# A change to a kernel

A Trainium2 kernel in Tile. Each change is traced through the code before it is run; then its result is given, and at the end why.

## The inputs

From the reference program:

~~~python
D_MODEL = 2048
BATCH = 1
SEQ = 256
DEPTH = 1
DEC_BATCH = 8
DEC_SEQ = 16
PAST_LEN = 128
CHUNK = 64
D_POOL = D_MODEL
POOL_WINDOWS = (2, 4, 8, 16)
N_POOL_GROUPS = len(POOL_WINDOWS)
POOL_GROUP = D_POOL // N_POOL_GROUPS
POOL_KEEP = max(POOL_WINDOWS) - 1
D_INNER = 2 * D_MODEL
SSD_HEAD_DIM = 64
SSD_HEADS = D_INNER // SSD_HEAD_DIM
SSD_GROUPS = 8
HEADS_PER_GROUP = SSD_HEADS // SSD_GROUPS
D_STATE = 128
CONV_W = 4
D_CONV = D_INNER + 2 * SSD_GROUPS * D_STATE
SSD_CHUNK = CHUNK
NORM_GROUP = D_INNER // SSD_GROUPS
D_FF = 4 * D_MODEL
N_BRANCH = 2
OFF_POOL = 0
OFF_Z = OFF_POOL + D_POOL
OFF_XBC = OFF_Z + D_INNER
OFF_DT = OFF_XBC + D_CONV
OFF_GATE = OFF_DT + SSD_HEADS
IN_COLS = OFF_GATE + N_BRANCH * D_MODEL
EPS = 1e-6
kernel_name = 'hybrid_pool_ssd_stream_step'
_drawn_inputs = setup_inputs
def setup_inputs(seed: int = 0) -> dict:
    key = jax.random.key(seed)
    ks = jax.random.split(key, 24)
    f32 = jnp.float32
    nrm = lambda k, shape, s: jax.random.normal(k, shape, f32) * s
    dt0 = jnp.exp(jax.random.uniform(ks[9], (DEPTH, SSD_HEADS), f32, math.log(1e-3), math.log(1e-1)))
    return {
        'x_prompt': nrm(ks[0], (BATCH, SEQ, D_MODEL), 1.0),
        'x_sample': nrm(ks[1], (DEC_BATCH, DEC_SEQ, D_MODEL), 1.0),
        'state_pool': nrm(ks[2], (DEPTH, DEC_BATCH, POOL_KEEP, D_POOL), 1.0),
        'state_conv': nrm(ks[3], (DEPTH, DEC_BATCH, CONV_W - 1, D_CONV), 1.0),
        'state_ssm': nrm(ks[4], (DEPTH, DEC_BATCH, SSD_HEADS, SSD_HEAD_DIM, D_STATE), 0.1),
        'w_in': nrm(ks[5], (DEPTH, D_MODEL, IN_COLS), D_MODEL ** -0.5),
        'pool_w': nrm(ks[6], (DEPTH, N_POOL_GROUPS, POOL_GROUP, POOL_GROUP), POOL_GROUP ** -0.5),
        'pool_scale': 1.0 + nrm(ks[7], (DEPTH, D_POOL), 0.1),
        'conv_w': nrm(ks[8], (DEPTH, CONV_W, D_CONV), CONV_W ** -0.5),
        'conv_b': nrm(ks[10], (DEPTH, D_CONV), 0.01),
        'dt_bias': dt0 + jnp.log(-jnp.expm1(-dt0)),
        'a_log': jnp.log(jax.random.uniform(ks[11], (DEPTH, SSD_HEADS), f32, 1.0, 16.0)),
        'd_skip': 1.0 + nrm(ks[12], (DEPTH, SSD_HEADS), 0.1),
        'ssd_norm': 1.0 + nrm(ks[13], (DEPTH, D_INNER), 0.1),
        'w_pool_proj': nrm(ks[14], (DEPTH, D_POOL, D_MODEL), D_POOL ** -0.5),
        'w_ssd_proj': nrm(ks[15], (DEPTH, D_INNER, D_MODEL), D_INNER ** -0.5),
        'w_out': nrm(ks[16], (DEPTH, D_MODEL, D_MODEL), D_MODEL ** -0.5),
        'g_mix_pre': 1.0 + nrm(ks[17], (DEPTH, D_MODEL), 0.1),
        'g_mix_post': 1.0 + nrm(ks[18], (DEPTH, D_MODEL), 0.1),
        'w_up': nrm(ks[19], (DEPTH, D_MODEL, D_FF), D_MODEL ** -0.5),
        'w_down': nrm(ks[20], (DEPTH, D_FF, D_MODEL), D_FF ** -0.5),
        'g_mlp_pre': 1.0 + nrm(ks[21], (DEPTH, D_MODEL), 0.1),
        'g_mlp_post': 1.0 + nrm(ks[22], (DEPTH, D_MODEL), 0.1),
    }
def setup_inputs(seed=0):
    import zlib
    import numpy as np
    out = dict(_drawn_inputs(seed))
    spreads = {}
    factors = {'conv_b': 3.425}
    for name, (base, spread) in spreads.items():
        noise = np.random.default_rng([zlib.crc32(name.encode()), seed]).standard_normal(out[name].shape)
        drawn = base * np.exp(spread * noise) if base else spread * noise
        out[name] = __import__('jax').numpy.asarray(drawn.astype(out[name].dtype))
    for name, factor in factors.items():
        out[name] = (out[name] * factor).astype(out[name].dtype)
    return out
~~~

## The kernel

This version passes the check below. Parts that the changes do not touch are left out, as marked.

~~~python
from contextlib import ExitStack, contextmanager, nullcontext
import concourse.bass as bass
import concourse.tile as tile
from concourse import mybir
F32 = mybir.dt.float32
F32R = mybir.dt.float32r
I32 = mybir.dt.int32
AF = mybir.ActivationFunctionType
ALU = mybir.AluOpType
PSUM = bass.MemoryType.PSUM
DRAM = bass.MemoryType.DRAM
P = 128
T = 384
TP = 256
NB = 8
TS_ = 16
DM = 2048
KD = DM // P
G = 8
NH = 64
# ... lines 21 to 27 left out
def build(ctx, tc, io):
    nc = tc.nc
    v, s, te, gp, sy = nc.vector, nc.scalar, nc.tensor, nc.gpsimd, nc.sync
    consts = ctx.enter_context(tc.tile_pool(name="consts", bufs=1))
    wpool = ctx.enter_context(tc.tile_pool(name="wpool", bufs=3))
    psm = ctx.enter_context(tc.tile_pool(name="psm", bufs=2, space=PSUM))
    pss = ctx.enter_context(tc.tile_pool(name="pss", bufs=6, space=PSUM))
    dram = ctx.enter_context(tc.tile_pool(name="dram", bufs=1, space=DRAM))
# ... lines 36 to 40 left out
    def mmtile(name):
        return psm.tile([P, 512], F32, tag="mm", name=name)
    def sstile(name):
        return pss.tile([P, 512], F32, tag="ss", name=name)
# ... lines 45 to 53 left out
        h = wpool.tile([P, 1024], F32R, tag="wh", name=f"wh_{name}")
        l = wpool.tile([P, 1024], F32R, tag="wl", name=f"wl_{name}")
# ... lines 56 to 66 left out
    def woven(a):
        return a.rearrange("p (a n) -> p n a", a=2)
    def pairs(a):
        return a.rearrange("p (n a) -> p n a", a=2)
    def even_odd(a):
        return a.rearrange("p (n a) -> p a n", a=2)
    def halves(a):
        return a.rearrange("p (a n) -> p a n", a=2)
# ... lines 75 to 77 left out
        te.matmul(out, wh, xh, start=first, stop=False, **how)
        te.matmul(out, wh, xl, start=False, stop=False, **how)
        return te.matmul(out, wl, xh, start=False, stop=last, **how)
    last = [None]
    bank = [mmtile]
# ... lines 83 to 92 left out
    def take(src, name):
# ... lines 94 to 97 left out
        got, hl = ready.pop(0)
# ... lines 99 to 102 left out
        for todo in steps:
# ... lines 104 to 107 left out
        for q, src in enumerate(units):
# ... lines 109 to 113 left out
    def moving(o, units, lhs, tail, done, pool=None, own=0, hook=None, mid=None, held=None):
        nk = 2 * len(units)
        n = len(units)
        def mm(b, wh, wl, k, k2):
            t = slice(b * P, b * P + P)
            c = slice(k2 * 512, k2 * 512 + 512)
            mh, ml = lhs[k][0][:, t], lhs[k][1][:, t]
            out, vh, vl = pairs(o[b]), woven(wh[:, c]), woven(wl[:, c])
            te.matmul(out, mh, vh, start=k == 0 and b != held, stop=False, skip_group_check=b == held)
            te.matmul(out, mh, vl, start=False, stop=False, skip_group_check=b == held)
            last[0] = te.matmul(out, ml, vh, start=False, stop=k == nk - 1, skip_group_check=b == held)
        for kp in range(n - tail):
            wh, wl = take(*units[kp])
            with behind(last[0] if chain[0] else None):
                for k2 in range(2):
                    for b in range(3):
                        mm(b, wh, wl, kp * 2 + k2, k2)
            if hook and kp in hook:
                hook[kp]()
        w = [wload(*units[kp]) for kp in range(n - tail, n - own)]
        for kp in range(n - own, n):
            f, name = wfetch(*units[kp])
            h = pool.tile([P, 1024], F32R, name=f"eh_{name}")
            l = pool.tile([P, 1024], F32R, name=f"el_{name}")
            s.activation(h, f, AF.Copy)
            v.tensor_tensor(l, f, h.bitcast(F32), ALU.subtract)
            w.append((h, l))
        for b in range(3):
            for i, (wh, wl) in enumerate(w):
                if mid and (b, i) in mid:
                    mid[b, i]()
                with behind(last[0] if mid else None):
                    for k2 in range(2):
                        mm(b, wh, wl, (n - tail + i) * 2 + k2, k2)
            done(b)
# ... lines 149 to 152 left out
        for _ in range(3):
# ... lines 154 to 163 left out
    def norm_bc(pool, sumsq, n, name, after=None, parts=None):
# ... lines 165 to 191 left out
    pa = pha.enter_context(tc.tile_pool(name="pha", bufs=2, reuse_waits="tile"))
# ... lines 193 to 201 left out
    for _ in range(NWARM):
# ... lines 203 to 233 left out
        s.activation(h, x, AF.Copy, scale=g1)
# ... lines 235 to 243 left out
        h = wpool.tile([P, 1024], F32R, tag="wh", name=f"wh_e{k}")[:, : n * 512]
        l = wpool.tile([P, 1024], F32R, tag="wl", name=f"wl_e{k}")[:, : n * 512]
# ... lines 246 to 283 left out
    for k in range(4, KD, 2):
        xsplit(k)
        xsplit(k + 1)
        hl = esplit(k)
# ... lines 288 to 313 left out
    with tc.tile_pool(name="phc", bufs=1, reuse_waits="tile") as pc, tc.tile_pool(name="phc2", bufs=2, reuse_waits="tile") as pc2:
        pst = pc.tile([P, KD, NB, 15], F32, name="pst")
        gp.dma_start(pst, io["state_pool"])
        bufs = []
# ... lines 318 to 321 left out
        A = [
# ... lines 323 to 325 left out
        def pool_tile(gi, k4):
            k = gi * 4 + k4
            ps = early[k] if k < 5 else proj(in_units(1 + k), xg, f"p{k}")
# ... lines 329 to 379 left out
        def pool_map(gi, after=None):
# ... lines 381 to 395 left out
        def gate_a(i):
            ps = proj([io["w_ga"][i, q] for q in range(2)], xg, f"ga{i}")
# ... lines 398 to 401 left out
        def pool_out(i, sg):
            ps = proj([io["w_pp"][i, q] for q in range(2)], A, f"pp{i}")
            v.tensor_tensor(halves(sg), even_odd(ps), halves(sg), ALU.mult)
            gp.dma_start(ma_scr[i], sg)
        def dt_phase(pb):
            ps = mmtile("pj_dt")[:, :T]
            for q in range(2):
                w = wpool.tile([P, 1024], F32, tag="w", name=f"w_dt{q}")
                hl = wpool.tile([P, 8, 2, NH], F32R, tag="wh", name=f"wh_dt{q}")
# ... lines 411 to 421 left out
            raw, ab, e, t1, t2, q = (n64(x) for x in ("raw", "ab", "e", "t1", "t2", "q"))
# ... lines 423 to 465 left out
        def dt_turn(srcs):
            for r in range(2):
                part = srcs[r * 8 : r * 8 + 8]
# ... lines 469 to 480 left out
        for gi in range(4):
            for k4 in range(4):
                rest = pool_tile(gi, k4)
                if gi == 1 and k4 < 2:
                    waiting.append(rest)
                else:
                    rest()
                if gi and k4 == (gi == 1):
                    if gi == 1:
                        bank[0] = sstile
                        sg = []
                        for i in range(4):
                            sg.append(gate_a(i))
                            if waiting:
                                with later():
                                    waiting.pop(0)()
# ... lines 497 to 500 left out
        for nb in range(4):
# ... lines 502 to 507 left out
    def gate_b(i, pool, tag, hook=None):
        ps = proj([io["w_gb"][i, q] for q in range(2)], xg, f"gb{i}", hook)
# ... lines 510 to 513 left out
        gp.dma_start(gb_scr[i], t)
    with tc.tile_pool(name="phd", bufs=2, reuse_waits="tile") as pd, tc.tile_pool(
        name="phd1", bufs=1, reuse_waits="tile"
    ) as pd1:
        cst_ = pd1.tile([P, 48, 9, 3], F32, name="cstate")
        gp.dma_start(cst_, io["state_conv"])
        cbuf = []
        for i in range(3):
            b = pd1.tile([P, 24, 19], F32, name=f"cbuf{i}")
            gp.memset(b[:, 0, :3], 0.0)
            cbuf.append(b)
        seg = lambda a: a.rearrange("p (b t) -> p b t", b=24)
        ncv = [0]
        def conv_in(ui, c, hook=None):
            ps = proj(in_units(ui), xg, f"x{c}", hook)
            b = cbuf[ncv[0] % 3]
            ncv[0] += 1
            with later():
                for a in range(2):
                    c12 = slice(a * 12, a * 12 + 12)
                    v.tensor_tensor(
                        b[:, c12, 3:],
                        even_odd(ps)[:, a].rearrange("p (b t) -> p b t", b=12),
# ... lines 537 to 539 left out
            with later() if ncv[0] <= 6 else behind(silu[0]):
                s.copy(b[:, 16:, :3], cst_[:, c, 1:])
            s.copy(b[:, 1:16, :3], b[:, 0:15, 16:])
            s.copy(cst_[:, c], b[:, 15:, 16:])
            return b
        silu = [None]
        def taps(b, c, tag, nb):
            a = pd.tile([P, T], F32, tag="cacc", name=f"cacc{c}")
            w = lambda j: vec[:, V_CW + c * 4 + j : V_CW + c * 4 + j + 1]
            s.activation(seg(a), b[:, :, 0:16], AF.Copy, scale=w(0))
            for j in range(1, 4):
                v.scalar_tensor_tensor(
                    out=seg(a), in0=b[:, :, j : j + 16], scalar=w(j), in1=seg(a), op0=ALU.mult, op1=ALU.add
# ... lines 553 to 556 left out
        def conv(ui, c, tag, nb, hook=None):
            return taps(conv_in(ui, c, hook), c, tag, nb)
        def doubled(o, src):
            for q in range(2):
                gp.dma_start(o[q::2], src.rearrange("(l t) n -> t l n", l=2))
        tokd = pd.tile([P, 2, NH], F32, name="tokd", bufs=1)
        gp.dma_start(d_scr, tok[:, 8])
        doubled(tokd, d_scr)
        def turned(src, i, o, od):
            xb, scr = [], t_scr[i]
            def turn():
                xb.append(pd.tile([P, T], F32, tag="xb", name=f"xb{i}"))
                v.transpose(xb[0], src)
            def spread():
                for q in range(4):
                    p32 = slice(q * 32, q * 32 + 32)
                    gp.dma_start(
# ... lines 574 to 577 left out
            nb = o.shape[1]
            def fetch():
                gp.dma_start(o[:, 0], scr[:P])
                rows = scr[P : nb * P].rearrange("(b t) n -> t b n", b=nb - 1)
                gp.dma_start(o[:64, 1:], rows[64:])
                gp.dma_start(o[64:, 1:], rows[:64])
                doubled(od, scr[TP:])
            steps.append(wait + [turn, spread, fetch])
# ... lines 586 to 594 left out
        class Pair:
            pass
        def pload(S):
            S.hs = pd.tile([P, NB, 2 * P], F32, tag="hs", name=f"hs{S.nm}")
            gp.dma_start(S.hs, io["ssm"][S.qd])
        def cload(S):
            S.cbcs = []
            for q in range(2):
                cbc = pd.tile([P, 2, T], F32, tag="cbc", name=f"cbc{S.nm}_{q}")
                s.dma_start(cbc, cum_scr[S.h0 + q * 2 : S.h0 + q * 2 + 2, :].partition_broadcast(P))
                S.cbcs.append(cbc)
        def t_cb(D):
            D.cb = sstile(f"cb{D.g}")
            for sb, t0, c0, n in ((0, 0, 0, 256), (1, P, 256, P), (2, TP, T, P)):
                i = te.matmul(
# ... lines 610 to 612 left out
        def t_yi(S):
            S.yi = S.py[:, 256:]
            for c in range(4):
                for r in range(2):
                    i = te.matmul(
# ... lines 618 to 624 left out
        def t_yT(S):
            S.Ys = []
            for q in range(2):
                Y = sstile(f"Y{S.nm}_{q}")
                i = te.transpose(Y[:, TP:T], S.yis[:, q], ident)
                S.Ys.append(Y)
            S.Yb = sstile(f"Yb{S.nm}")
            return i
        lower, upper = slice(0, 64), slice(64, P)
        def t_Y(S):
            for q in range(2):
                Ya, Yb = S.Ys[q], S.Yb[:, q * TP : q * TP + TP]
                for r, sb, e0, n, o, c0 in (
                    (lower, 0, 0, TP, Ya, 0),
                    (upper, 0, 64, 192, Yb, 0),
                    (upper, 1, TP, P, Yb, 64),
                    (lower, 1, TP + 64, 64, Ya, 192),
                    (lower, 2, T + 64, 64, Ya, TP + 64),
                    (upper, 2, T, 64, Yb, 192),
                ):
                    for h in range(2):
                        i = te.matmul(
# ... lines 647 to 651 left out
                            skip_group_check=True,
                        )
            return i
        def t_pp(S, py):
            S.pp = py[:, :256]
            for b in range(2):
                for bl, xl in ((0, 0), (0, 1), (1, 0)):
                    i = te.matmul(
                        pairs(S.pp),
# ... lines 661 to 664 left out
                        skip_group_check=True,
                    )
            return i
        def bside(D):
# ... lines 669 to 671 left out
            with dve_later():
                s.activation(D.Bhl[:, 0], D.Bt, AF.Copy)
                v.tensor_tensor(D.Bhl[:, 1], D.Bt, D.Bhl[:, 0].bitcast(F32), ALU.subtract)
                s.activation(D.Bd[:, 0], D.BD, AF.Copy, scale=sign)
                v.scalar_tensor_tensor(
                    out=D.Bd[:, 1], in0=D.BD, scalar=sign, in1=D.Bd[:, 0].bitcast(F32), op0=ALU.mult, op1=ALU.subtract
                )
        def cside(D):
            D.Cm = pd.tile([P, 2, P], F32, tag="Cm", name=f"Cm{D.g}", bufs=1)
            v.tensor_tensor(
                D.Cm,
                D.CT[:, TP:].unsqueeze(1).to_broadcast([P, 2, P]),
# ... lines 684 to 686 left out
        def mside(D):
            D.cbm = pd.tile([P, 512], F32, tag="cbm", name=f"cbm{D.g}", bufs=1)
            mask = cst[:, C_MASK : C_MASK + 512]
            v.tensor_tensor(D.cbm[:, :TP], D.cb[:, :TP], mask[:, :TP], ALU.mult)
            for lo, hi in ((lower, upper), (upper, lower)):
                v.tensor_tensor(D.cbm[lo, TP:], D.cb[hi, TP:], mask[hi, TP:], ALU.mult)
# ... lines 693 to 700 left out
        def xside(S):
            S.xdt = pd.tile([P, 2, 3, P], F32, tag="xdt", name=f"xdt{S.nm}", bufs=1)
            for q in range(2):
                tv = S.xT[:, q].rearrange("p b (h q) -> p b h q", h=2)
                for o, i, nb in ((S.xdt, 3, 3), (S.xT, 6, 2)):
                    done = v.tensor_tensor(
# ... lines 707 to 712 left out
            with behind(done):
# ... lines 714 to 716 left out
        def hside(S):
            S.xhl = pd.tile([P, 2, 2, 2, P], F32R, tag="xhl", name=f"xhl{S.nm}", bufs=1)
            S.split = s.activation(S.xhl[:, 0], S.xT[:, :, :2], AF.Copy)
            v.tensor_tensor(S.xhl[:, 1], S.xT[:, :, :2], S.xhl[:, 0].bitcast(F32), ALU.subtract)
            S.xd = pd.tile([P, 2, 2, P], F32R, tag="xd", name=f"xd{S.nm}", bufs=1)
            with behind(S.split):
                s.activation(S.xd, S.xD, AF.Copy)
            v.scalar_tensor_tensor(
# ... lines 725 to 729 left out
                op1=ALU.subtract,
            )
        def eside(S, q):
            if q == 0:
                S.E = pd.tile([P, 4, 512], F32, tag="E", name=f"E{S.nm}", bufs=1)
            for hh in (q * 2, q * 2 + 1):
                ch = S.cbcs[q][:, hh % 2]
                for row, t0, e0 in ((0, 0, 0), (9, P, P), (1, P, TP), (2, TP, T)):
                    s.activation(
                        S.E[:, hh, e0 : e0 + P],
                        ch[:, t0 : t0 + P],
                        AF.Relu,
                        bias=tok[:, row, S.h0 + hh : S.h0 + hh + 1],
                        scale=-1.0,
                    )
        def expside(S):
            s.activation(S.E, S.E, AF.Exp, scale=-1.0)
# ... lines 747 to 755 left out
        def state(S):
            def t_su():
                su = [sstile(f"su{S.nm}_{q}") for q in range(4)]
                for l in range(2):
                    for part in range(2):
                        for q in range(4):
                            t = slice(q * 32, q * 32 + 32)
                            i = te.matmul(
                                pairs(su[q][:, l * 256 : l * 256 + 256]),
                                S.D.Bd[t, part, l],
                                S.xd[t, l].rearrange("p j n -> p n j"),
                                start=part == 0,
                                stop=part == 1,
                            )
                for q in range(4):
                    hr = S.hs[:, q::4].rearrange("p h (a n) -> p h a n", a=2)
                    v.tensor_tensor(hr, hr, su[q].rearrange("p (h n a) -> p h a n", h=2, a=2), ALU.add)
                return i
            lump(t_su)
            gp.dma_start(io["new_ssm_s"][S.qd], S.hs)
        def final(S):
            D, g = S.D, S.g
            pe = pd.tile([P, 2, P], F32, tag="pe", name=f"pe{S.nm}", bufs=1)
            s.copy(pe, even_odd(S.pp))
            s.dma_start(io["new_ssm_p"][S.qd], pe.rearrange("p j n -> p (j n)"))
            if S.jp == 0:
                D.ssum = pd.tile([P, T], F32, tag="ssum", name=f"ssum{g}", bufs=1)
            for q, j in enumerate(S.js):
                x, z = D.xs[j], D.zs[j]
                i = v.scalar_tensor_tensor(
# ... lines 786 to 790 left out
                    op1=ALU.add,
                )
                if q == 0:
                    S.taken = i
                xm = x[:, 64 : 64 + TP]
                v.tensor_tensor(xm, xm, S.Yb[:, q * TP : q * TP + TP], ALU.add)
                v.tensor_tensor(z, z, x, ALU.mult)
                if j == 0:
                    s.activation(D.ssum, z, AF.Square)
                else:
                    qs = pd.tile([P, T], F32, tag="ysq", name=f"ysq{g}_{j}")
                    s.activation(qs, z, AF.Square)
                    gp.tensor_tensor(D.ssum, D.ssum, qs, ALU.add)
        def finish(D):
            D.bc = norm_bc(pd, D.ssum, 512, f"g{D.g}", last[0], D.parts)
        def store(D):
            bc = D.bc
            for j in range(4):
# ... lines 809 to 813 left out
                gp.dma_start(a_scr[i], z)
        def pair(D, jp):
            S = Pair()
            S.D, S.g, S.jp, S.js = D, D.g, jp, (jp * 2, jp * 2 + 1)
            S.nm, S.qd = f"{D.g}_{jp}", D.g * 2 + jp
# ... lines 819 to 821 left out
        for g in range(G):
            cs = [g * 4, 32 + g, g * 4 + 1, 40 + g, g * 4 + 2, g * 4 + 3]
            names = [f"x{c}" for c in cs] + [f"z{g}_{j}" for j in range(4)]
            queue.extend((in_units(17 + g * 10 + i)[q], f"{nm}_{q}") for i, nm in enumerate(names) for q in range(2))
        queue.extend((io["w_gb"][i, q], f"gb{i}_{q}") for i in range(KD) for q in range(2))
        queue.extend((io["w_ssd"][i, q], f"sp{i}_{q}") for i in range(KD) for q in range(4))
        queue.extend((io["w_out"][nb, kp], f"wo{nb}_{kp}") for nb in range(4) for kp in range(8 if nb < 3 else 3))
        prev = None
        for g in range(G + 1):
            if g == G:
# ... lines 832 to 842 left out
                def between():
                    with later():
                        for fn in work.pop(0):
# ... lines 846 to 848 left out
                py = mmtile("pp_last")
# ... lines 850 to 853 left out
                final(prev.p[1])
# ... lines 855 to 866 left out
            def first():
                D.xs.append(taps(b0, g * 4, "xs", 6))
            seen = []
            def first_behind():
                seen.append(1)
                if len(seen) == 2:
                    with later():
                        first()
                    xturned(D, g, 0)
            if g:
                first()
# ... lines 878 to 889 left out
            D.xs.append(conv(u0 + 2, g * 4 + 1, "xs", 6))
# ... lines 891 to 896 left out
            D.done = silu[0]
# ... lines 898 to 902 left out
            S.py = mmtile(f"py{S.nm}")
# ... lines 904 to 912 left out
            if g:
                state(prev.p[1])
                final(prev.p[1])
            D.xs.append(taps(b2, g * 4 + 2, "xs", 6))
# ... lines 917 to 920 left out
            D.xs.append(conv(u0 + 5, g * 4 + 3, "xs", 6))
            xturned(D, g, 3)
            with nullcontext() if g else behind(D.done):
                eside(S, 0)
            def zproj(j):
                ps = proj(in_units(u0 + 6 + j), xg, f"z{g}_{j}")
                z = pd.tile([P, T], F32, tag="zs", name=f"zs{g}_{j}", bufs=8)
                with later():
                    v.tensor_tensor(halves(z), even_odd(ps), halves(rstd), ALU.mult)
                    s.activation(z, z, AF.Silu)
                D.zs.append(z)
# ... lines 932 to 935 left out
            with nullcontext() if g else behind(S.split):
# ... lines 937 to 939 left out
            with nullcontext() if g else behind(S.split):
# ... lines 941 to 951 left out
            S1.py = mmtile(f"py{S1.nm}")
# ... lines 953 to 958 left out
            final(S)
            if g:
                with behind(S.taken):
                    store(prev)
            prev = D
        gp.dma_start(io["new_conv"], cst_)
    ms_ = []
    mpool = ExitStack()
    with ExitStack() as phe:
        pe1 = phe.enter_context(tc.tile_pool(name="phe", bufs=1, reuse_waits="tile"))
        pe2 = phe.enter_context(tc.tile_pool(name="phe2", bufs=4, reuse_waits="tile"))
        pe4 = phe.enter_context(tc.tile_pool(name="phe4", bufs=2, reuse_waits="tile"))
        ab = []
        def aload():
            for i in (len(ab), len(ab) + 1):
                a = pe2.tile([P, T], F32, tag="ar", name=f"ar{i}")
                sy.dma_start(a, a_scr[i])
                h = pe1.tile([P, T], F32R, name=f"abh{i}")
                l = pe1.tile([P, T], F32R, name=f"abl{i}")
                with later():
                    s.activation(h, a, AF.Copy)
                    v.tensor_tensor(l, a, h.bitcast(F32), ALU.subtract)
                ab.append((h, l))
        for i in range(8, KD):
            gate_b(i, pe4, "gbt", aload)
        chain[0] = False
        main.close()
        mp = mpool.enter_context(tc.tile_pool(name="mp", bufs=1, side="right", reuse_waits="tile"))
        for i in range(KD):
            ma, gb = (mp.tile([P, T], F32, tag=f"{n}r", name=f"{n}r{i}", bufs=2) for n in ("ma", "gb"))
            gp.dma_start(ma, ma_scr[i])
            gp.dma_start(gb, gb_scr[i])
            ps = proj([io["w_ssd"][i, q] for q in range(4)], ab, f"sp{i}")
            h = mp.tile([P, T], F32R, name=f"mh{i}")
            l = mp.tile([P, T], F32R, name=f"ml{i}")
            v.tensor_tensor(halves(gb), even_odd(ps), halves(gb), ALU.mult)
            v.tensor_tensor(ma, ma, gb, ALU.add)
            s.activation(h, ma, AF.Copy)
# ... lines 997 to 1004 stand in the diff
        v.tensor_tensor(pre, st[:, b, 0:1], st[:, b, 1:2], ALU.add)
        v.tensor_tensor(pre, pre, st[:, b, 2:3], ALU.add)
        v.tensor_scalar(pre, pre, 1.0 / DM, EPS, ALU.mult, ALU.add)
        root[0] = s.activation(rt, st[:, b, 3:4], AF.Sqrt, bias=pre, scale=1.0 / DM)
        v.tensor_scalar(ms, st[:, b, 3:4], 1.0 / DM, pre, ALU.mult, ALU.add)
        v.reciprocal(y, rt)
        v.tensor_scalar(ms, ms, y, y, ALU.mult, ALU.mult)
        if doubled:
            root[1] = v.scalar_tensor_tensor(out=y, in0=ms, scalar=3.0, in1=y, op0=ALU.subtract, op1=ALU.mult)
            return y
        v.tensor_scalar(ms, ms, -0.5, 1.5, ALU.mult, ALU.add)
        v.tensor_tensor(y, y, ms, ALU.mult)
        return y
    blk = lambda i: slice(i * 512, i * 512 + 512)
# ... lines 1019 to 1025 stand in the diff
            k = len(xs2)
            xs2.append((pool.tile([P, T], F32R, name=f"x1h{k}"), pool.tile([P, T], F32R, name=f"x1l{k}")))
    xtiles(pg0, NE)
    with tc.tile_pool(name="phf", bufs=1, side="right", reuse_waits="tile") as pf, tc.tile_pool(
        name="phf2", bufs=2, side="right", reuse_waits="tile"
    ) as pf2:
        hm = pf.tile([P, 3, DM], F32, name="hm")
        st = pf.tile([P, 3, 4], F32, name="st1")
        st2 = pf.tile([P, 3, 4], F32, name="st2")
        phk = ExitStack()
        pk = phk.enter_context(tc.tile_pool(name="phk", bufs=1, reuse_waits="tile"))
        ys = [None] * 3
        ca, cd = [None], [None]
        def act(fn):
            with behind(ca[0]):
                ca[0] = fn()
        def dve(fn):
            with behind(cd[0]):
                cd[0] = fn()
        def residual(b, i):
            xb = x1[:, b, blk(i)]
            dve(
                lambda: v.scalar_tensor_tensor(
                    out=xb, in0=hm[:, b, blk(i)], scalar=ys[b], in1=xb, op0=ALU.mult, op1=ALU.add
                )
            )
        def square(b, i):
            q = pf2.tile([P, 512], F32, tag="q", name=f"q2_{b}_{i}", bufs=1)
            act(lambda: s.activation(q, x1[:, b, blk(i)], AF.Square, accum_out=st2[:, b, i : i + 1]))
        A, L = [], []
        def turn(o, blocks, ks):
            with behind(last[0]):
                j = 0
                for k in ks:
                    for b in blocks:
                        i = te.transpose(o[:, j * P : j * P + P], x1[:, b, k * P : k * P + P], ident)
                        j += 1
            last[0] = i
        def early_turn():
            j = len(A)
            A.append(sstile(f"trm{j}"))
            turn(A[j], (0, 1), (2 * j, 2 * j + 1))
        def late_turn():
            i = len(L)
            L.append(sstile(f"trl{i}"))
            turn(L[i], (2,), range(4 * i, 4 * i + 4))
        def part(k, late):
            i = k % 4 if late else k % 2
            o = L[k // 4] if late else A[k // 2]
            t = slice(P, 192) if late else slice(0, P)
            n = P if late else TP
            g1 = vec[:, V_GMLP + k : V_GMLP + k + 1]
            h, l = (halves(a)[:, :, t] for a in xs2[k])
            return halves(o[:, i * n : i * n + n]), h, l, g1
        def hi(ks, late):
            for k in ks:
                src, h, l, g1 = part(k, late)
                act(lambda: s.activation(h, src, AF.Copy, scale=g1))
        def lo(ks, late):
            for k in ks:
                src, h, l, g1 = part(k, late)
                dve(
                    lambda: v.scalar_tensor_tensor(
                        out=l, in0=src, scalar=g1, in1=h.bitcast(F32), op0=ALU.mult, op1=ALU.subtract
# ... lines 1090 to 1096 left out
        for nb in range(4):
            gpo = pf2.tile([P, 512], F32, tag="gpo", name=f"gpo{nb}", bufs=1)
            sy.dma_start(gpo, io["g_mix_post"][blk(nb)].partition_broadcast(P))
            s.activation(gpo, gpo, AF.Copy, scale=-0.5)
            o = [sstile(f"wo{nb}_{b}") for b in range(3)]
            def scaled(b, nb, o, gpo):
                return v.tensor_tensor(hm[:, b, blk(nb)], o[b], gpo, ALU.mult)
            def done(b):
                q = pf2.tile([P, 512], F32, tag="q", name=f"q1_{nb}_{b}", bufs=1)
                sq = lambda: s.activation(q, o[b], AF.Square, accum_out=st[:, b, nb : nb + 1])
                if nb < 3:
                    sq()
                    scaled(b, nb, o, gpo)
                    return
                act(sq)
                with behind(ca[0]), behind(cd[0]):
                    ys[b] = postnorm(pf2, st, b, "n1", doubled=True)
                ca[0], cd[0] = root[0], root[1]
                if b == 2:
                    return
                for i in range(3):
                    residual(b, i)
                dve(lambda: scaled(b, nb, o, gpo))
                residual(b, 3)
                if b == 1:
                    square(0, 0)
                    square(0, 1)
            moving(
                o,
                [(io["w_out"][nb, kp], f"wo{nb}_{kp}") for kp in range(8)],
                ms_,
                5 if nb == 3 else 0,
                done,
                pk,
                5 if nb == 3 else 0,
                None,
# ... lines 1133 to 1139 stand in the diff
        chain[0] = True
        front, back = slice(0, P), slice(P, 192)
        def weft(a, t):
            return halves(a)[:, :, t].rearrange("p a n -> p n a")
        def prod(ns, ks, t=slice(0, 192)):
            with behind(last[0]):
                for k in ks:
                    for n in ns:
                        w = uw[n + k // 8 * 2]
                        c = slice(k % 8 * P, k % 8 * P + P)
                        ins = mm3(
                            pairs(ups[n])[:, t],
                            w[0][:, c],
                            w[1][:, c],
                            weft(xs2[k][0], t),
                            weft(xs2[k][1], t),
                            k == 0,
                            k == KD - 1,
                            skip_group_check=True,
                        )
            last[0] = ins
        def prod_back(ns, ks):
            with behind(last[0]):
                for xl in (0, 1):
                    for k in ks:
                        for n in ns:
                            w = uw[n + k // 8 * 2]
                            c = slice(k % 8 * P, k % 8 * P + P)
                            for half in (0, 1) if xl == 0 else (0,):
                                ins = te.matmul(
                                    pairs(ups[n])[:, back],
# ... lines 1171 to 1174 left out
                                    skip_group_check=True,
                                )
            last[0] = ins
        def chained(src, name):
            w, _ = wfetch(src, name)
            h = wpool.tile([P, 1024], F32R, tag="wh", name=f"wh_{name}")
            l = wpool.tile([P, 1024], F32R, tag="wl", name=f"wl_{name}")
            act(lambda: s.activation(h, w, AF.Copy))
            dve(lambda: v.tensor_tensor(l, w, h.bitcast(F32), ALU.subtract))
            return h, l
        for _ in range(3):
# ... lines 1186 to 1189 left out
        dve(lambda: scaled(2, 3, o, gpo))
# ... lines 1191 to 1207 left out
        late_turn()
        hi((10, 11), False)
        hi(range(8, 12), True)
        square(1, 1)
        lo((8, 9, 10, 11), False)
        lo(range(8, 12), True)
        prod((0, 1), (4, 5))
        early_turn()
        late_turn()
        hi(range(12, 16), False)
        hi(range(12, 16), True)
        lo(range(12, 16), False)
        lo(range(12, 16), True)
        prod((0, 1), (6, 7))
        prod((0,), range(8, 16))
        uw.append(chained(io["w_up"][1, 1], "up1_1"))
        prod((1,), range(8, KD))
# ... lines 1225 to 1230 stand in the diff
        with behind(cd[0]):
            for b in range(3):
                y = postnorm(pf2, st2, b, "n2")
                v.tensor_scalar(dgh[:, b, :], ident, y, None, ALU.mult)
                v.scalar_tensor_tensor(
                    out=dgl[:, b, :], in0=ident, scalar=y, in1=dgh[:, b, :].bitcast(F32), op0=ALU.mult, op1=ALU.subtract
                )
        ups.append(sstile("pj_up2")[:, :T])
        uw = {2: u20, 4: wload(io["w_up"][2, 1], "up2_1")}
        prod((2,), range(12))
        bc = sstile("bc2")[:, :T]
        with behind(last[0]):
            te.matmul(pairs(bc), onesr, woven(dgh.rearrange("p b t -> p (b t)")), start=True, stop=False)
# ... lines 1244 to 1320 stand in the diff
    c[:, C_IDENT : C_IDENT + P] = np.eye(P)
    c[:, C_ONES : C_ONES + P] = 1.0
    tri = i[:, None] <= i[None, :]
    same = (i[:, None] // TS_) == (i[None, :] // TS_)
    c[:, C_MASK : C_MASK + P] = tri
    c[:, C_MASK + P : C_MASK + 2 * P] = 1.0
    c[:, C_MASK + 2 * P : C_MASK + 3 * P] = tri
    c[:, C_MASK + 3 * P : C_MASK + 4 * P] = tri & same
    even = (i // TS_) % 2 == 0
    c[:, C_CM : C_CM + P] = even
    c[:, C_CM + P : C_CM + 2 * P] = ~even
    for b in range(NB):
        c[b * TS_ : b * TS_ + TS_, C_BM + b] = 1.0
    for g, w in enumerate(WINDOWS):
        c[:, C_RC + g * 16 : C_RC + g * 16 + 16] = 1.0 / np.minimum(w, np.arange(16) + 1)
    m = np.ones(T, np.float32)
    m[0] = m[P] = 0.0
    m[TP::TS_] = 0.0
    c[:, C_SCAN : C_SCAN + T] = m
    return c
def _tiles(np, w, cols):
    kt = w.shape[0] // P
    return np.stack([w[:, c : c + P].reshape(kt // 8, 8, P, P).transpose(0, 2, 1, 3).reshape(kt // 8, P, 1024) for c in cols])
def _moving(np, w):
    r, c = w.shape
# ... lines 1346 to 1348 left out
def kernel(**inputs):
# ... lines 1350 to 1359 left out
    xcat = np.concatenate([a["x_prompt"].reshape(TP, DM), a["x_sample"].reshape(P, DM)])
# ... lines 1361 to 1373 left out
    d = {
# ... lines 1375 to 1379 left out
        "x_tok": xcat.reshape(3, P, DM),
# ... lines 1381 to 1384 left out
        "w_ga": _tiles(np, w_in, range(12352, 12352 + DM, P)),
        "w_gb": _tiles(np, w_in, range(12352 + DM, 12352 + 2 * DM, P)),
        "w_pp": _tiles(np, a["w_pool_proj"][0], range(0, DM, P)),
        "w_ssd": _tiles(np, a["w_ssd_proj"][0], range(0, DM, P)),
        "w_out": _moving(np, a["w_out"][0]),
        "w_up": _tiles(np, a["w_up"][0], range(0, 4 * DM, P)),
        "w_down": np.ascontiguousarray(
            _moving(np, a["w_down"][0]).reshape(4, 8, 4, P, 1024).transpose(1, 0, 2, 3, 4)
# ... lines 1393 to 1401 left out
        "g_mlp_post": a["g_mlp_post"][0],
    }
    outs = {
        "y": (3, P, DM),
# ... lines 1406 to 1411 left out
    io = {k: nc.dram_tensor(k, x.shape, F32, kind="ExternalInput").ap() for k, x in d.items()}
    for k, shp in outs.items():
        io[k] = nc.dram_tensor(k, shp, F32, kind="ExternalOutput").ap()
    with tile.TileContext(nc) as tc, ExitStack() as ctx:
        build(ctx, tc, io)
    r = run_bass_kernel_spmd(nc, [d], core_ids=[0]).results[0]
    y = r["y"].reshape(T, DM)
    npool = r["new_pool"].transpose(2, 3, 0, 1).reshape(9, 15, DM)
# ... lines 1420 to 1422 left out
    return (
        c(y[:TP].reshape(1, TP, DM)),
        c(y[TP:].reshape(NB, TS_, DM)),
        c(npool[:1].reshape(1, 1, 15, DM)),
        c(nconv[:1].reshape(1, 1, 3, 6144)),
        c(r["new_ssm_p"].reshape(16, P, 4, 64).transpose(0, 2, 3, 1)).reshape(1, 1, NH, 64, P),
        c(npool[1:].reshape(1, NB, 15, DM)),
# ... lines 1430 to 1432 left out
~~~

## The check

Each version is built for the chip and then run in the instruction-level simulator with its race detector on. The run must end, and the outputs must be finite and agree with the reference within bounds. A version can fail by a data race, a semaphore race, a deadlock, NaN or inf, wrong values, a read of memory that it has not written, or a refusal by the build. The simulator fills memory that was never written with NaN and refuses most reads of bytes that still belong to an earlier tile. Tile gives a tile its slot at its first write; tiles of one tag take their slots in the order in which the code first writes them, while other ready work may be reordered; a deadlock over slots is found when the kernel is built.

## Change 1, to the kernel above

~~~diff
--- before.py
+++ after.py
@@ -997,8 +997,11 @@
             v.tensor_tensor(l, ma, h.bitcast(F32), ALU.subtract)
             ms_.append((h, l))
     res = ctx.enter_context(tc.tile_pool(name="res", bufs=1, reuse_waits="tile"))
-    x1 = res.tile([P, 3, DM], F32, name="x1")
     r2 = res.tile([P, T], F32, name="r2")
+    xpool = ExitStack()
+    xp = xpool.enter_context(tc.tile_pool(name="xp", bufs=1, side="right", reuse_waits="tile"))
+    x1 = xp.tile([P, 3, DM], F32, name="x1")
+    x1_scr = [dram.tile([P, DM], F32, name=f"x1_scr{b}") for b in range(3)]
     root = [None, None]
     def postnorm(pool, st, b, name, doubled=False):
         pre, ms, rt, y = (pool.tile([P, 1], F32, tag=f"n{i}", name=f"n{i}_{name}{b}", bufs=3) for i in range(4))
@@ -1019,7 +1022,8 @@
     for b in range(3):
         sy.dma_start(x1[:, b, :], io["x_tok"][b])
     NE = 4
-    pg0 = ctx.enter_context(tc.tile_pool(name="pg0", bufs=1, reuse_waits="tile"))
+    upool = ExitStack()
+    pg0 = upool.enter_context(tc.tile_pool(name="pg0", bufs=1, reuse_waits="tile"))
     xs2 = []
     def xtiles(pool, n):
         for _ in range(n):
@@ -1133,7 +1137,7 @@
                 {(2, 3): first_turns} if nb == 3 else None,
             )
         phk.close()
-        pga = ctx.enter_context(tc.tile_pool(name="pga", bufs=1, reuse_waits="tile"))
+        pga = upool.enter_context(tc.tile_pool(name="pga", bufs=1, reuse_waits="tile"))
         xtiles(pga, KD - NE)
         ups = [mmtile(f"pj_up{n}")[:, :T] for n in range(2)]
         uw = [wload(io["w_up"][n, q], f"up{n}_{q}") for n, q in ((0, 0), (1, 0), (0, 1))]
@@ -1225,6 +1229,8 @@
         chain[0] = False
         for b, i in ((1, 2), (1, 3), (2, 0), (2, 1), (2, 2), (2, 3)):
             square(b, i)
+        for b in range(3):
+            gp.dma_start(x1_scr[b], x1[:, b, :])
         u20 = chained(io["w_up"][2, 0], "up2_0")
         dgh = pf.tile([P, 3, P], F32R, name="dgh2")
         dgl = pf.tile([P, 3, P], F32R, name="dgl2")
@@ -1244,77 +1250,198 @@
             last[0] = te.matmul(pairs(bc), onesr, woven(dgl.rearrange("p b t -> p (b t)")), start=False, stop=True)
         prod((2,), range(12, KD))
         s.copy(halves(r2), even_odd(bc))
+    xpool.close()
     mpool.close()
-    with tc.tile_pool(name="phg", bufs=1, reuse_waits="tile") as pg, tc.tile_pool(
-        name="phg2", bufs=2, reuse_waits="tile"
+    with tc.tile_pool(name="phg", bufs=1, side="right", reuse_waits="tile") as pg, tc.tile_pool(
+        name="phg2", bufs=2, side="right", reuse_waits="tile"
     ) as pg2:
-        hacc = pg.tile([P, 3, DM], F32, name="hacc")
-        gpo = pg.tile([P, DM], F32, name="gpo2")
-        gp.dma_start(gpo, io["g_mlp_post"].partition_broadcast(P))
-        s.activation(gpo, gpo, AF.Copy, scale=-0.5)
-        st3 = pg.tile([P, 3, 4], F32, name="st3")
-        pg.tile([P, 112], F32, name="pad_e")
         NC = 8
+        HALVES = (("b22", "V", "U", "W"), ("b21", "X", "b11"))
+        USES = {
+            "b11": ((0, 0), (7, 2)),
+            "b21": ((1, 3), (7, 5)),
+            "b22": ((2, 8), (8, 9)),
+            "X": ((3, 4),),
+            "U": ((4, 6),),
+            "W": ((5, 7),),
+            "V": ((6, 1), (8, 2)),
+        }
+        SEEDED = (0, 1, 3, 4, 5)
+        LEFT = {(0, 0): 1, (0, 1): 2, (1, 0): 3, (1, 1): 6, (2, 0): 7, (2, 1): 8}
+        first = {m: f for fs in reversed(HALVES) for f in reversed(fs) for m, _ in USES[f]}
+        final = {m: f for fs in HALVES for f in fs for m, _ in USES[f]}
+        FH, FL = [None] * 2, [None] * 2
+        V2 = [None] * 2
+        def ff_tile(f8, ps, plain):
+            g, q, p = f8 // 4, f8 % 4 // 2, f8 % 2
+            if f8 % 4 == 0:
+                FL[g] = pg2.tile([P, 2, 10, P], F32R, tag=f"fl{g}", name=f"fl{g}", bufs=1)
+                FH[g] = pg2.tile([P, 2, 10, P], F32R, tag=f"fh{g}", name=f"fh{g}", bufs=1)
+            if q == 0:
+                V2[p] = pg2.tile([P, 10, P], F32, tag="ff", name=f"ff{g}{p}", bufs=2)
+            t = V2[p][:, q * 3 : q * 3 + 3, :].rearrange("p s t -> p (s t)")
+            for c, w in ((slice(0, TP), slice(0, P)), (slice(TP, T), slice(P, 192))):
+                v.scalar_tensor_tensor(
+                    out=halves(t[:, c]), in0=even_odd(ps)[:, :, w], scalar=0.0, in1=halves(r2[:, c]), op0=ALU.max, op1=ALU.mult
+                )
+            s.activation(t, t, AF.Square)
+            if plain:
+                h, l = (a[g][:, p, q * 3 : q * 3 + 3, :].rearrange("p s t -> p (s t)") for a in (FH, FL))
+                s.activation(h, t, AF.Copy)
+                v.tensor_tensor(l, t, h.bitcast(F32), ALU.subtract)
+            elif q:
+                x = V2[p]
+                for o, a, b in ((6, 1, 4), (7, 0, 6), (8, 3, 7), (9, 5, 2), (1, 1, 0)):
+                    v.tensor_tensor(x[:, o], x[:, a], x[:, b], ALU.subtract)
+                s.activation(FH[g][:, p], x, AF.Copy)
+                v.tensor_tensor(FL[g][:, p], x, FH[g][:, p].bitcast(F32), ALU.subtract)
+        acc = pg.tile([P, 18, 512], F32, name="acc")
+        hacc = lambda b, nb: acc[:, nb // 2 * 9 + LEFT[b, nb % 2], :]
+        nraw = [0]
+        def raw(name):
+            nraw[0] += 1
+            if nraw[0] % 3 == 0:
+                return wpool.tile([P, 1024], F32, tag="w", name=f"w_{name}")
+            return pg.tile([P, 1024], F32, tag="wd", name=f"w_{name}", bufs=6)
+        def split(w, name):
+            h = wpool.tile([P, 1024], F32R, tag="wh", name=f"wh_{name}")
+            l = wpool.tile([P, 1024], F32R, tag="wl", name=f"wl_{name}")
+            s.activation(h, w, AF.Copy)
+            v.tensor_tensor(l, w, h.bitcast(F32), ALU.subtract)
+            return h, l
+        def down_pair(c8, np_):
+            bank, kept = {}, {}
+            src = lambda i, j, g: io["w_down"][c8, np_ * 2 + j - 1, g * 2 + i - 1]
+            def load(f, g, i, j):
+                w = raw(f"{f}{c8}_{np_}{g}")
+                sy.dma_start(w, src(i, j, g))
+                return w
+            def add(o, a, b):
+                v.tensor_tensor(o, a, b, ALU.add)
+                return o
+            def form(f, g):
+                k = lambda n: kept[n, g]
+                if f in ("b11", "b21", "b22"):
+                    return load(f, g, int(f[1]), int(f[2]))
+                if f in ("U", "V"):
+                    w = load(f, g, 1, 2)
+                    gp.dma_start(w, src(*((1, 1) if f == "U" else (2, 2)), g), accum_op=ALU.add)
+                    return w
+                if f == "W":
+                    return add(k("U"), k("U"), k("b22"))
+                return add(k("b21"), k("b21"), k("W"))
+            def taken(m):
+                o, dst = bank[m], acc[:, np_ * 9 + m, :]
+                if c8 == 0 or m in SEEDED:
+                    s.copy(dst, o)
+                else:
+                    v.tensor_tensor(dst, o, dst, ALU.add)
+            for part in HALVES:
+                for g in range(2):
+                    for f in part:
+                        w = kept[f, g] = form(f, g)
+                        wh, wl = split(w, f"{f}{c8}_{np_}{g}")
+                        for m, slot in USES[f]:
+                            if m not in bank:
+                                bank[m] = (mmtile if m > 6 else sstile)(f"wd{c8}_{np_}_{m}")
+                                if c8 and m in SEEDED:
+                                    s.copy(bank[m], acc[:, np_ * 9 + m, :])
+                            held = c8 > 0 and m in SEEDED
+                            for k2 in range(2):
+                                c = slice(k2 * 512, k2 * 512 + 512)
+                                mh, ml = FH[g][:, k2, slot, :], FL[g][:, k2, slot, :]
+                                out, vh, vl = pairs(bank[m]), woven(wh[:, c]), woven(wl[:, c])
+                                begin = g + k2 == 0 and first[m] == f
+                                end = g == 1 and k2 == 1 and final[m] == f
+                                te.matmul(out, mh, vh, start=begin and not held, stop=False, skip_group_check=held)
+                                te.matmul(out, mh, vl, start=False, stop=False, skip_group_check=held)
+                                te.matmul(out, ml, vh, start=False, stop=end, skip_group_check=held)
+                            if g and final[m] == f:
+                                taken(m)
+        def converted():
+            q = lambda m: acc[:, m::9, :]
+            return [
+                lambda o=o, a=a, b=b, op=op: v.tensor_tensor(q(o), q(a), q(b), op)
+                for o, a, b, op in (
+                    (1, 1, 0, ALU.add),
+                    (0, 5, 0, ALU.subtract),
+                    (3, 3, 6, ALU.subtract),
+                    (3, 3, 0, ALU.subtract),
+                    (4, 4, 0, ALU.add),
+                    (2, 2, 4, ALU.add),
+                    (6, 6, 4, ALU.add),
+                )
+            ]
+        todo = []
         for c8 in range(NC):
-            hh = []
+            plain = c8 == NC - 1
+            if plain:
+                todo = converted()
             for f8 in range(8):
                 f = c8 * 8 + f8
                 ps = ups[f] if f < 3 else proj([io["w_up"][f, 0], io["w_up"][f, 1]], xs2, f"up{f}")
-                t = pg2.tile([P, T], F32, tag="t", name=f"ht{f}")
-                for c, w in ((slice(0, TP), slice(0, P)), (slice(TP, T), slice(P, 192))):
-                    v.scalar_tensor_tensor(
-                        out=halves(t[:, c]), in0=even_odd(ps)[:, :, w], scalar=0.0, in1=halves(r2[:, c]), op0=ALU.max, op1=ALU.mult
-                    )
-                s.activation(t, t, AF.Square)
-                h = pg2.tile([P, T], F32R, tag=f"hh{f8}", name=f"hh{f}", bufs=1)
-                l = pg2.tile([P, T], F32R, tag=f"hl{f8}", name=f"hl{f}", bufs=1)
-                s.activation(h, t, AF.Copy)
-                v.tensor_tensor(l, t, h.bitcast(F32), ALU.subtract)
-                hh.append((h, l))
-            for nb in range(4):
-                o = [sstile(f"wd{c8}_{nb}_{b}") for b in range(3)]
-                end = c8 == NC - 1 and nb == 3
-                held = 2 if end else None
-                if end:
-                    s.copy(o[held], hacc[:, held, blk(nb)])
-                def done(b):
-                    dst = hacc[:, b, blk(nb)]
-                    if c8 == 0:
-                        s.copy(dst, o[b])
-                        return
-                    if b == held:
-                        dst = o[b]
-                    else:
-                        v.tensor_tensor(dst, o[b], dst, ALU.add)
-                    if c8 < NC - 1:
-                        return
-                    q = pg2.tile([P, 512], F32, tag="q3", name=f"q3_{nb}_{b}")
-                    s.activation(q, dst, AF.Square, accum_out=st3[:, b, nb : nb + 1])
-                    if nb < 3:
-                        v.tensor_tensor(dst, dst, gpo[:, blk(nb)], ALU.mult)
-                        return
-                    if b == 0:
-                        pg.tile([P, 128], F32, name="pad_z")
-                    z3 = pg.tile([P, 512], F32, name=f"z3_{b}")
-                    v.tensor_tensor(z3, dst, gpo[:, blk(nb)], ALU.mult)
-                    y = postnorm(pg2, st3, b, "n3", doubled=True)
-                    for i in range(4):
-                        z = z3 if i == 3 else hacc[:, b, blk(i)]
-                        for n, c in enumerate((slice(0, 256), slice(256, 512)) if b + i == 5 else (slice(0, 512),)):
-                            v.scalar_tensor_tensor(
-                                out=z[:, c], in0=z[:, c], scalar=y, in1=x1[:, b, blk(i)][:, c], op0=ALU.mult, op1=ALU.add
-                            )
-                            (s if n else sy).dma_start(io["y"][b][:, blk(i)][:, c], z[:, c])
-                moving(
-                    o,
-                    [(io["w_down"][c8, nb, kp], f"wd{c8}_{nb}_{kp}") for kp in range(4)],
-                    hh,
-                    4 if end else 0,
-                    done,
-                    pg,
-                    2 if end else 0,
-                    held=held,
-                )
+                ff_tile(f8, ps, plain)
+                if todo:
+                    todo.pop(0)()
+            if not plain:
+                for np_ in range(2):
+                    down_pair(c8, np_)
+        upool.close()
+        pz = ctx.enter_context(tc.tile_pool(name="pz", bufs=1, reuse_waits="tile"))
+        x1 = pz.tile([P, 3, DM], F32, name="x1b")
+        gpo = pz.tile([P, DM], F32, name="gpo2")
+        gp.dma_start(gpo, io["g_mlp_post"].partition_broadcast(P))
+        for b in range(3):
+            gp.dma_start(x1[:, b, :], x1_scr[b])
+        s.activation(gpo, gpo, AF.Copy, scale=-0.5)
+        st3 = pz.tile([P, P], F32, name="st3")[:, :12].rearrange("p (b n) -> p b n", b=3)
+        hh = []
+        for f8 in range(8):
+            g, q, p = f8 // 4, f8 % 4 // 2, f8 % 2
+            flat = lambda a: a[:, p, q * 3 : q * 3 + 3, :].rearrange("p s t -> p (s t)")
+            hh.append((flat(FH[g]), flat(FL[g])))
+        c8 = NC - 1
+        class Own:
+            @staticmethod
+            def tile(shape, dtype, name):
+                return pz.tile(shape, dtype, name=name)
+        for nb in range(4):
+            o = [sstile(f"wd{c8}_{nb}_{b}") for b in range(3)]
+            end = nb == 3
+            held = 2 if end else None
+            if end:
+                s.copy(o[held], hacc(held, nb))
+            def done(b):
+                dst = hacc(b, nb)
+                if b == held:
+                    dst = o[b]
+                else:
+                    v.tensor_tensor(dst, o[b], dst, ALU.add)
+                q = pz.tile([P, 512], F32, tag="q3", name=f"q3_{nb}_{b}", bufs=2)
+                s.activation(q, dst, AF.Square, accum_out=st3[:, b, nb : nb + 1])
+                if nb < 3:
+                    v.tensor_tensor(dst, dst, gpo[:, blk(nb)], ALU.mult)
+                    return
+                z3 = pz.tile([P, 512], F32, name=f"z3_{b}")
+                v.tensor_tensor(z3, dst, gpo[:, blk(nb)], ALU.mult)
+                y = postnorm(pz, st3, b, "n3", doubled=True)
+                for i in range(4):
+                    z = z3 if i == 3 else hacc(b, i)
+                    for n, c in enumerate((slice(0, 256), slice(256, 512)) if b + i == 5 else (slice(0, 512),)):
+                        v.scalar_tensor_tensor(
+                            out=z[:, c], in0=z[:, c], scalar=y, in1=x1[:, b, blk(i)][:, c], op0=ALU.mult, op1=ALU.add
+                        )
+                        (s if n else sy).dma_start(io["y"][b][:, blk(i)][:, c], z[:, c])
+            moving(
+                o,
+                [(io["w_down"][c8, nb, kp], f"wd{c8}_{nb}_{kp}") for kp in range(4)],
+                hh,
+                4 if end else 0,
+                done,
+                Own,
+                2 if end else 0,
+                held=held,
+            )
 def _consts(np):
     c = np.zeros((P, C_END), np.float32)
     i = np.arange(P)
~~~

### Trace

1. The hunks, in order.
   - `x1` leaves `res` for a right-side pool `xp`, and three DRAM tiles `x1_scr` appear.
   - `pg0` and `pga` move under `upool`.
   - `x1` is stored to `x1_scr` on the gpsimd queue.
   - `xpool` and `mpool` close, and `phg`/`phg2` open on the right.
   - The down projection for `c8` 0..6 becomes seven 2x2 block products plus a third row, in banks m = 0..8 kept in `acc` [P,18,512].
   - `converted()` turns the sums into outputs.
   - `c8` 7 stays plain, with a new left pool `pz` holding `x1b`, `gpo2`, `st3`, `q3`, `z3` and the `eh`/`el` tiles through `Own`.

2. Is the block algebra exact? Write A00..A21 for slots 0,3 / 1,4 / 2,5.
   - The subtractions give x6=A10-A11, x7=A00-x6, x8=A01-x7, x9=A21-A20, x1=A10-A00, in that order. x6 reads slot 1 before it is overwritten.
   - U=b11+b12, V=b12+b22, W=U+b22, X=b21+W.
   - q1+q0 = A00b11+A01b21.
   - q0 becomes x7W-A00b11. Then q3 = A11X-x1V-x7W+A00b11 = A11b21+A10b11, because W-V=b11.
   - q4 = x6U+x7W-A00b11. q2+q4 = A01b22+A00b12, and q6+q4 = A10b12+A11b22.
   - m7 is A20b11+A21b21, and m8 is A20V+x9b22 = A20b12+A21b22.
   - `LEFT` maps (0,0),(0,1),(1,0),(1,1),(2,0),(2,1) to 1,2,3,6,7,8, which are these results. The algebra is exact.

3. Do the weight indices match the activations? `src(i, j, g)` reads nb = np_*2+j-1 and kp = g*2+i-1. A kp unit holds two 512-column rows k2, so f8 = g*4+(i-1)*2+k2. `ff_tile` uses g=f8//4, q=f8%4//2, p=f8%2, and the matmul reads `FH[g][:, k2, slot, :]`. The two agree. All ten slots are written before the split: 0..5 by q=0,1, and 6..9 by the loop. In the plain pass only 0..5 are written and read.

4. Are start flags and banks right?
   - `first` gives m2 and m8 to b22, m6 to V, m4 to U, m5 to W, m1 and m7 to b21, m3 to X and m0 to b11. `final` gives m8 to V and m7 to b11.
   - Each bank gets one start, at g+k2==0.
   - Part one holds four `ss` banks and one `mm`; part two holds three and one. Six and two slots suffice.

5. Seeded banks use `s.copy(bank[m], ...)` with no `first_mm` matmul. The Trainium skill (PSUM) states that engine writes leave the written bits alone and that `first_mm` clears the whole bank, so the previous occupant must have covered all 512 columns. Earlier `wd` tiles do, through `pairs(bank[m])`. A 384-column `proj` tile in an `ss` bank would not. `proj` takes its bank from a function whose setting by this phase is in lines left out, so this point stays undecided. If those tiles are `mm`, the banks m7 and m8, which they precede, are not seeded.

6. Raw weights: can slots lock? Pair one takes nraw 1..10. U_0 and U_1 are 3 and 6, in `w`; 9 is the next `w`, after X_0 has read U_0. In pair two, U_0=13 stays live over 14, 16 and 17 in `wd`, with six slots. In pair three (21..30) the U tiles are 23 and 26 in `wd`. No request needs a slot whose release lies behind it.

7. Operand legality: the `accum_op` DMA is on `gp`, which the Trainium skill's DMA page requires for accumulation; its destination tile was written by `sy.dma_start`, and Tile orders the two on that tile. `x1_scr` is written after the last `residual` and read under the same names into `x1b`. `st3` is a 12-column view whose elements are each written by `accum_out`.

8. Pool order: on the right, `mp`, `xp`, `phf`, `phf2` close in reverse. On the left, `phk` closes before `pga` opens, and `upool` closes before `pz`. The nesting is sound.

9. Space while `c8` runs, in bytes per partition.
   - `acc` 18*512*4 = 36864.
   - `fl0`, `fl1`, `fh0`, `fh1`: 4*10240 = 40960.
   - `ff` 2*5120 = 10240.
   - `wd` 6*4096 = 24576.
   - `phg` and `phg2` together: 112640.
   - `wpool` (`w`, `wh`, `wl`, three each): 36864. `r2`: 1536. `xs2`: 16*2*1536 = 49152.
   - The total is 200192, below about 208 KiB, leaving about 12,600 for `consts`.

10. Space after `upool.close()`: which blocks are gone? `xs2` only. `phg` and `phg2` are still open, since the code stands inside their `with`, so the six `wd` slots and both `ff` slots remain reserved.
    - `pz`: `x1b` 24576, `gpo2` 8192, `st3` 512, `q3` 2*2048 = 4096, `z3` 3*2048 = 6144.
    - `Own.tile` returns `pz.tile(shape, dtype, name=name)` with distinct names. With own=2 that is two `eh` and two `el` tiles, 4*4096 = 16384.
    - `postnorm`: four tags of three small tiles, 384 at 32 bytes each.
    - `pz` total: 60288, against 49152 freed.

11. The sum at the end is 112640+36864+1536+60288 = 211328, leaving about 1,500 of about 212,800.
    - What else must be live? `vec` and `ident` are used in the `phf` block, after `main.close()`, so they sit in a pool that outlives it; `onesr` is used there too.
    - `vec` needs at least 48*4 conv columns and 16 `V_GMLP` columns: 832 bytes. `ident` is 512, and `onesr`, a 128-column operand, 512. That is 1856, already past about 1,500.
    - If `ident` is a slice of the whole `cst` (mask 512, scan 384 and more columns), the excess is several KiB.
    - The earlier kernel's same point was about 10 KB smaller: `eh`/`el` were there too, but its `phg` tiles and `x1` together were smaller than `phg` and the new end tiles.

12. Is the limit firm? The Trainium skill (SBUF) gives about 208 KiB usable after the DMA scratch, and the kernel uses gpsimd DMAs. The earlier `phf` peak (x1, `hm`, `mh`/`ml`, five `eh`/`el` pairs and `wpool` among its tiles) comes to about 203.8 KB before `consts`, so the design already ran close to that line. The exact placement of `consts` and of the constructor is left out, which keeps some doubt.

13. Weighing: algebra, indices, slots and ordering close. The seeded banks depend on an unseen line and would show only in the run. The space excess is met first, when the pools are laid out. The forecast is a refusal by the build for lack of SBUF in the final phase.

Verdict before the run: the build refuses it (chance of passing: 33 in 100).

### Result

The version was refused by the build.

~~~text
ValueError: Not enough space for pool "pz" with 58.875 kb per partition, max_allocated=0 in MemoryType.SB. There was 52.46875 kb per partition left
  Pool allocated at kernel.py:1390
  line 1542, in kernel: with tile.TileContext(nc) as tc, ExitStack() as ctx:
~~~

## Trying a fix

Steps 10 and 11 found this fault. Pool `pz` asks for 58.875 kb, step 10's 60288 bytes, and 52.46875 kb, 53728 bytes, is left: 6560 short. A repair has to end the reservation of the six dead `wd` slots, 24576 bytes, before `pz` opens.

~~~diff
--- before.py
+++ after.py
@@ -1257,4 +1257,6 @@
     ) as pg2:
         NC = 8
+        rpool = ExitStack()
+        pr = rpool.enter_context(tc.tile_pool(name="phr", bufs=6, side="right", reuse_waits="tile"))
         HALVES = (("b22", "V", "U", "W"), ("b21", "X", "b11"))
         USES = {
@@ -1303,5 +1305,5 @@
             if nraw[0] % 3 == 0:
                 return wpool.tile([P, 1024], F32, tag="w", name=f"w_{name}")
-            return pg.tile([P, 1024], F32, tag="wd", name=f"w_{name}", bufs=6)
+            return pr.tile([P, 1024], F32, tag="wd", name=f"w_{name}", bufs=6)
         def split(w, name):
             h = wpool.tile([P, 1024], F32R, tag="wh", name=f"wh_{name}")
@@ -1387,4 +1389,5 @@
                 for np_ in range(2):
                     down_pair(c8, np_)
+        rpool.close()
         upool.close()
         pz = ctx.enter_context(tc.tile_pool(name="pz", bufs=1, reuse_waits="tile"))
~~~

The new right-side pool opens after `phg2` and closes before it, so the nesting holds and the space during the loop is unchanged. At `pz` the room becomes 53728 + 24576 = 78304 bytes against 60288, which leaves 18016. The `wd` tiles have no reader after the last `down_pair`. The remaining risk is a fault that the refusal hid: the seeded banks of step 5, the accumulating DMAs, or a numerical bound. Chance of passing: 77 in 100.

The patched version passed the check.

The run confirms that the pools now fit and that no other check fails; the patched version was not run on a chip. The patch cures the fault: the request keeps its size and the room grows. It gives up only that some `pz` tiles may now lie on former `wd` bytes and wait for their last readers. The `wd` slots were not the only ones that a repair could free, as the words "A repair has to" above suggest: by the numbers, moving the two `ff` slots, 10240 bytes, to such an early-closed pool would also cover the shortage of 6560. That variant was not run.

## Why change 1 failed

A new pool must fit in what the still open pools leave, and a tag holds its slots until its own pool closes, whether or not its tiles are dead. The first half is the message's rule; the passing run, with only the owner of `wd` changed, bears out the second. The earlier kernel also made `eh` and `el` tiles, but its printed pools at that stage came to about 200576 bytes against 211328 here.

On a chip. The build refuses this version, so no program exists and nothing reaches a chip.

The trace in hindsight. The forecast was right, and steps 10 and 11 decided it. Step 4's "Each bank gets one start" is true only of banks that are not seeded: after `c8` 0 the seeded ones get none (`start=begin and not held`), as step 5 goes on to say. The trace's spare bytes, about 1,500, left out the constants; with the limit of about 208 KiB the message implies about 8,000 bytes for tiles that the trace did not count, which settles the doubt in steps 11 and 12. Those two rested partly on left-out lines for the constants' size. Step 5 rested on the unseen setting of `proj`'s bank; the patched version keeps the same seeding and passed the simulator.

To carry over. When a change opens a new pool late, list which pools are still open at that line and add their bytes to the new pool's, including tiles made through a helper such as `Own`. Tags whose last tile is dead still reserve their slots until their own pool closes.
